# A change to a kernel

A Trainium2 kernel in raw Bass. Each change is traced through the code before it is run; then its result is given, and at the end why.

## The inputs

From the reference program:

~~~python
D_MODEL = 2048
BATCH = 1
SEQ = 256
DEPTH = 2
N_MIXERS = 2
N_ATTN_LAYERS = (DEPTH + 1) // 2
N_CONV_LAYERS = DEPTH // 2
HEAD_DIM = 128
N_HEADS = D_MODEL // HEAD_DIM
N_KV_HEADS = 4
N_REP = N_HEADS // N_KV_HEADS
IDX_HEADS = 16
IDX_DIM = 64
TOPK_MAX = 256
Q_BLOCK = 128
CONV_WIDTH = 3
FFN_HIDDEN = int(math.ceil(8 * D_MODEL / 3 / 256) * 256)
ROPE_THETA = 10000.0
RMS_EPS = 1e-6
Q_COLS = N_HEADS * HEAD_DIM
KV_COLS = N_KV_HEADS * HEAD_DIM
QI_COLS = IDX_HEADS * IDX_DIM
ATTN_IN_COLS = Q_COLS + 2 * KV_COLS + QI_COLS + IDX_DIM + IDX_HEADS
ATTN_SPLITS = (Q_COLS, Q_COLS + KV_COLS, Q_COLS + 2 * KV_COLS,
               Q_COLS + 2 * KV_COLS + QI_COLS, Q_COLS + 2 * KV_COLS + QI_COLS + IDX_DIM)
kernel_name = "hybrid_dsa_shortconv_swiglu"
_drawn_inputs = setup_inputs
def setup_inputs(seed: int = 0) -> dict:
    key = jax.random.key(seed)
    ks = jax.random.split(key, 16)
    f32 = jnp.float32
    def w(k, shape, fan_in):
        return jax.random.normal(k, shape, f32) * (fan_in ** -0.5)
    def gain(k, shape):
        return 1.0 + 0.02 * jax.random.normal(k, shape, f32)
    na, nc = N_ATTN_LAYERS, N_CONV_LAYERS
    return {
        "x": jax.random.normal(ks[0], (BATCH, SEQ, D_MODEL), f32),
        "attn_norm": gain(ks[1], (na, D_MODEL)),
        "attn_w_in": w(ks[2], (na, D_MODEL, ATTN_IN_COLS), D_MODEL),
        "attn_q_norm": gain(ks[3], (na, HEAD_DIM)),
        "attn_k_norm": gain(ks[4], (na, HEAD_DIM)),
        "attn_w_out": w(ks[5], (na, N_HEADS * HEAD_DIM, D_MODEL), N_HEADS * HEAD_DIM),
        "conv_norm": gain(ks[6], (nc, D_MODEL)),
        "conv_w_in": w(ks[7], (nc, D_MODEL, 3 * D_MODEL), D_MODEL),
        "conv_w": w(ks[8], (nc, CONV_WIDTH, D_MODEL), CONV_WIDTH),
        "conv_w_out": w(ks[9], (nc, D_MODEL, D_MODEL), D_MODEL),
        "ffn_norm": gain(ks[10], (DEPTH, D_MODEL)),
        "ffn_w_gate": w(ks[11], (DEPTH, D_MODEL, FFN_HIDDEN), D_MODEL),
        "ffn_w_up": w(ks[12], (DEPTH, D_MODEL, FFN_HIDDEN), D_MODEL),
        "ffn_w_down": w(ks[13], (DEPTH, FFN_HIDDEN, D_MODEL), FFN_HIDDEN),
    }
def setup_inputs(seed=0):
    import zlib
    import numpy as np
    out = dict(_drawn_inputs(seed))
    spreads = {}
    factors = {'attn_q_norm': 8.0, 'attn_k_norm': 8.0, 'conv_norm': 2.828, 'ffn_norm': 3.277}
    for name, (base, spread) in spreads.items():
        noise = np.random.default_rng([zlib.crc32(name.encode()), seed]).standard_normal(out[name].shape)
        drawn = base * np.exp(spread * noise) if base else spread * noise
        out[name] = jnp.asarray(drawn.astype(out[name].dtype))
    for name, factor in factors.items():
        out[name] = (out[name] * factor).astype(out[name].dtype)
    return out
~~~

## The kernel

This version passes the check below. Parts that the changes do not touch are left out, as marked.

~~~python
from contextlib import ExitStack
import numpy as np
import concourse.bass as bass
from concourse import mybir
from concourse.alu_op_type import AluOpType as ALU
ACT = mybir.ActivationFunctionType
F32 = mybir.dt.float32
F32R = mybir.dt.float32r
AX_X = mybir.AxisListType.X
P = 128
TOK = 256
D = 2048
KT = D // P
HEADS, KV, REP, HD = 16, 4, 4, 128
IH, ID = 16, 64
F = 5632
FT = F // P
# ... lines 18 to 20 left out
DEEP = 8
SLOT = 1024
WIDE, NARROW = 512, 256
# ... lines 24 to 30 left out
S_AO = S_QKV + KV * 12
S_GU0 = S_AO + 4 * 8
S_DN0 = S_GU0 + (FT // 4) * 16
S_CV = S_DN0 + 4 * 22
S_CO = S_CV + 4 * 24
S_GU1 = S_CO + 4 * 8
S_DN1 = S_GU1 + (FT // 4) * 16
S_END = S_DN1 + 4 * 22
BLOCKS = FT // 4
def stage_at(n):
    return n % RING if n < S_AO else (n - S_AO) % DEEP
def landed(n, loop_slots=0, i=0):
    if n < S_AO:
        return 16 * (n // RING + 1) + 16 * (loop_slots // RING) * i
    sooner = S_AO // RING if stage_at(n) < RING else 0
    return 16 * (sooner + (n - S_AO) // DEEP + 1) + 16 * (loop_slots // DEEP) * i
def trunk(nc, x, attn_w_in, attn_w_out, conv_w_in, conv_w_out, w_gate, w_up, w_down,
          gains, head_gains, conv_taps, tables, mats, bounds, out):
    with ExitStack() as ctx:
        def sb(name, shape, dt=F32, stack=ctx):
            return stack.enter_context(nc.sbuf_tensor(name, shape, dt))
        def sem(name):
            return ctx.enter_context(nc.semaphore(name))
        stage = sb("stage", [P, DEEP, SLOT])
        w_hi = sb("w_hi", [P, RING, SLOT], F32R)
        w_lo = sb("w_lo", [P, RING, SLOT], F32R)
        xs = sb("xs", [P, KT, 2 * TOK], F32R)
# ... lines 58 to 67 left out
        t_raw = sb("t_raw", [P, 3, WIDE], stack=raw_part)
# ... lines 69 to 76 left out
        t_hi = sb("t_hi", [P, 3, WIDE], F32R, stack=in_ffn)
        t_lo = sb("t_lo", [P, 3, WIDE], F32R, stack=in_ffn)
# ... lines 79 to 117 left out
        part.close()
        whole = ExitStack()
# ... lines 120 to 127 stand in the diff
        b_part = sb("b_part", [P, 4, TOK], stack=conv_part)
        ytap = sb("ytap", [P, 4, TOK], stack=conv_part)
# ... lines 130 to 135 left out
        act_rows, gate_rows, b_rows, junk_rows = (by_rows(buf) for buf in (total, gated, b_part, square))
        scaled = total
        mixed = gated[:, 0:2, :].rearrange("p a (b t) -> p (a b) t", b=2)
        whole_hidden = total[:, 0:2, :]
        mixed_hidden = total[:, 2:4, :].rearrange("p a (b t) -> p (a b) t", b=2)
        sh = xs[:, KT // 2:, :].rearrange("p k (b t) -> p (k b) t", b=2)
        def f32(ap):
            return ap.bitcast(F32)
        ps = ctx.enter_context(nc.psum_tensor("ps", [P, 8, 512], F32))
# ... lines 145 to 152 left out
        loaded = [sem(f"loaded{i}") for i in range(DEEP)]
# ... lines 154 to 160 left out
        xs_ready = sem("xs_ready")
        res_added = sem("res_added")
        x_scaled = sem("x_scaled")
# ... lines 164 to 171 stand in the diff
        whole_made = sem("whole_made")
        rows_in = sem("rows_in")
        hidden_step = sem("hidden_step")
# ... lines 175 to 177 left out
        evicted = sem("evicted")
# ... lines 179 to 246 left out
        conv_step = sem("conv_step")
        conv_mixed_hi = sem("conv_mixed_hi")
# ... lines 249 to 263 left out
        def bcast(ap, tiles):
            return ap.unsqueeze(1).to_broadcast([P, tiles, ap.shape[1]])
# ... lines 266 to 272 left out
        def merged(*steps):
            out = {}
            for part_steps in steps:
                for at, some in part_steps.items():
                    out[at] = out.get(at, []) + some
            return out
        X_BANKS = (2, 6)
        STREAM_BANKS = ((0, 2), (2, 4), (0, 2))
        QI_BANKS = ((0, 2), (2, 4))
# ... lines 282 to 291 stand in the diff
        TAIL_PAIRS = 3
        DOWN_SLOTS = (*((j // 2, j % 2) for j in range(FT - 2 * TAIL_PAIRS)),
                      *((kp, side) for side in range(2) for kp in range(FT // 2 - TAIL_PAIRS, FT // 2)))
        DOWN_EVICTS = 4
        CONV_FORMS = (4, 6, 2)
        FORM_SLOTS = (7, 13, 19, 25, 31)
        TAKE_SLOT = 41
        CONV_UNITS = 4
        LAYER_EVICTS = EVICTS * (BLOCKS + CONV_UNITS) + 2 * DOWN_EVICTS
        LAYER_UNITS = BLOCKS + 2 + CONV_UNITS
        CONV_PAIRS = ((4, 6), *((2, 4, 6),) * (CONV_UNITS - 1))
        CONV_MIXED = sum(map(len, CONV_PAIRS))
        FFN_MIXED, DN_MIXED = len(MIXED_PAIRS), len(DN_PAIRS)
        ALL_FFN_MIXED = (BLOCKS - 1) * FFN_MIXED + len(LAST_MIXED)
        LAYER_MIXED = ALL_FFN_MIXED + 2 * DN_MIXED + CONV_MIXED
        def mixed_of(i):
            return LAST_MIXED if isinstance(i, int) and i == BLOCKS - 1 else MIXED_PAIRS
# ... lines 309 to 316 left out
        def conv_mixed(i):
            return ALL_FFN_MIXED + 2 * DN_MIXED + sum(map(len, CONV_PAIRS[:i]))
        block = ctx.enter_context(nc.Block())
        @block.sync
        def _(sp):
            def load(n, pos, rows_of, width, depth=RING):
# ... lines 323 to 325 left out
                dst = stage[:, pos, 0:k * width].rearrange("p (k n) -> p k n", k=k)
# ... lines 327 to 346 left out
            with sp.Fori(0, KV) as g:
                n = S_QKV + 12 * g
                for s in range(4):
                    rows4 = slice(s * 4 * P, (s + 1) * 4 * P)
                    sp.wait_ge(lo_done, n + s - (RING - 1))
                    dst = stage[:, s, :].rearrange("p (k n) -> p k n", k=4)
                    for side, arrived in ((0, loaded[s]), (1, v_loaded[s])):
                        src = w_in[rows4, D + side * KV * HD:][:, bass.ds(HD * g, HD)]
# ... lines 355 to 403 left out
        def _(pe):
            def stream(n, banks, width, tiles, moving, ready=None, count=P, place=0, after=None,
                       only=None, every=1):
                per = SLOT // width if width >= NARROW else 4
                step = width if width >= NARROW else count
# ... lines 409 to 508 left out
            def score_heads(i):
# ... lines 510 to 513 left out
                for h in range(4):
                    half = slice(ID * (h % 2), ID * (h % 2) + ID)
# ... lines 516 to 609 left out
            last = KV - 1
# ... lines 611 to 619 left out
            def turn_hidden(blocks):
                pe.wait_ge(hid_made, 2 * blocks + 2)
                turn_rows(act_rows, FFN_TURN).then_inc(hid_turned, 1)
            def product(bank, x_of, b_hi, b_lo, start, stop):
                hi, lo = x_of
                pe.matmul(ps[:, bank, :], hi, b_hi, start=start, stop=False)
                pe.matmul(ps[:, bank, :], hi, b_lo, start=False, stop=False)
# ... lines 627 to 632 stand in the diff
                if form == 3:
                    return half(hs, 2 * kp, 1)
                return sh[:, 3 * s + form, 0:P], sh[:, 3 * s + form, P:TOK]
            def half_slot(slot, kk):
                cols = slice(kk * WIDE, (kk + 1) * WIDE)
                return w_hi[:, slot, cols], w_lo[:, slot, cols]
            def plain_slot(n, j, kp, side, pairs, operand, bank_free, p3_done=None):
# ... lines 640 to 650 left out
            def mixed_pair(n, kp, mixed_pairs, count, operand, mixed_operand, bank_free):
                s = mixed_pairs.index(kp)
                first, last = s == 0, s == len(mixed_pairs) - 1
                k1, k2 = 2 * kp, 2 * kp + 1
                g, u = 2 * kp % RING, (2 * kp + 1) % RING
                if first:
                    for bank in (P1, P5):
                        bank_free(bank)
                pe.wait_ge(lo_done, n + 2 * kp + 1)
                product(P1, half(operand, k1, 0), *half_slot(g, 0), first, last)
                product(P2, half(operand, k2, 0), *half_slot(g, 1), False, False).then_inc(slot_used, 1)
                pe.wait_ge(lo_done, n + 2 * kp + 2)
                product(P3, mixed_operand(kp, s, 2), *half_slot(u, 1), False, False)
                product(P5, mixed_operand(kp, s, 0), *half_slot(u, 0), first, last).then_inc(slot_used, 1)
# ... lines 665 to 673 stand in the diff
                    pe.wait_ge(p1_taken, LAYER_UNITS * layer + i + 1)
                else:
                    pe.wait_ge(evicted, ffn_evicts(layer, i) + EVICT_NO[bank])
            def evicted_of_down(layer, u, bank):
                if bank == P1:
                    pe.wait_ge(p1_taken, LAYER_UNITS * layer + BLOCKS + u + 1)
                elif bank in (P5, P6, P7):
                    pe.wait_ge(evicted, down_evicts(layer, u) + EVICT_NO[bank])
# ... lines 682 to 687 left out
            def ffn(layer, first, q):
                def free_at_first(bank):
                    if bank in (P2, P4):
                        pe.wait_ge(res_added, 4 * q - 1)
                    elif bank in (P1, P5):
                        pe.wait_ge(res_added, 4 * q)
                    elif bank in (P6, P7):
                        pe.wait_ge(x_scaled, 16 * layer + 16)
                def body(i, first_time):
                    n = first + 16 * i
                    def free_later(bank):
                        evicted_of_ffn(layer, i - 1, bank)
                        if bank in (P6, P7):
                            pe.wait_ge(hidden_ready, BLOCKS * layer + i)
                    bank_free = free_at_first if first_time else free_later
                    for kp in range(KT // 2):
                        if first_time and kp % 2 == 0:
                            pe.wait_ge(xs_ready, 4 * q + kp // 2 + 1)
                        if kp in mixed_of(i):
                            mixed_pair(n, kp, mixed_of(i), LAYER_MIXED * layer + FFN_MIXED * i, xs, x_mixed, bank_free)
                        else:
                            plain_slot(n, 2 * kp, kp, 0, KT // 2, xs, bank_free)
                            if kp == 1 and first_time:
                                turn_res(q, 3)
                            elif kp == 1:
                                turn_hidden(BLOCKS * layer + i - 1)
                            plain_slot(n, 2 * kp + 1, kp, 1, KT // 2, xs, bank_free)
                body(0, True)
                with pe.Fori(1, BLOCKS - 1) as i:
                    body(i, False)
                body(BLOCKS - 1, False)
            def down(layer, first):
                blocks = BLOCKS * (layer + 1)
                for u in range(2):
                    n = first + FT * u
                    def bank_free(bank):
                        if u:
                            evicted_of_down(layer, 0, bank)
                        else:
                            evicted_of_ffn(layer, BLOCKS - 1, bank)
                        if bank in (P6, P7):
                            if u == 0:
                                pe.wait_ge(hidden_ready, blocks)
                            elif layer == 0:
                                pe.wait_ge(xs_ready, 10)
                    if u == 0:
                        pe.wait_ge(hidden_ready, blocks - 1)
                    for j, (kp, side) in enumerate(DOWN_SLOTS):
                        if kp not in DN_PAIRS:
                            plain_slot(n, j, kp, side, FT // 2, hs, bank_free,
                                       half_made if u and layer and j == FT - 1 else None)
                        elif side == 0:
                            if u == 0:
                                pe.wait_ge(mixed_hidden_ready, DN_MIXED * layer + DN_PAIRS.index(kp) + 1)
                            mixed_pair(n, kp, DN_PAIRS, LAYER_MIXED * layer + ALL_FFN_MIXED + DN_MIXED * u, hs,
                                       hidden_mixed, bank_free)
                        if u == 0 and j == 2:
                            turn_hidden(blocks - 1)
                        if layer == 0 and u and j in (1, 3):
                            turn_res(2, j // 2)
# ... lines 748 to 756 left out
            for i in range(CONV_UNITS):
                n = S_CV + 24 * i
                def bank_free(bank):
                    if i == 0:
                        evicted_of_down(0, 1, bank)
                        if bank in (P6, P7):
                            pe.wait_ge(xs_ready, 12)
# ... lines 764 to 767 left out
                    else:
                        pe.wait_ge(evicted, conv_evicts(i - 1) + EVICT_NO[bank])
                for kp in range(KT // 2):
                    if i == 0 and kp % 2 == 0:
                        pe.wait_ge(xs_ready, 4 * 2 + kp // 2 + 1)
                    if kp in CONV_PAIRS[i]:
                        if i == 0:
# ... lines 775 to 781 stand in the diff
                    if kp < 2 and i == 0:
                        turn_res(2, 2 + kp)
                    elif kp == 0:
                        turn_b(i - 1)
                pe.wait_ge(evicted, conv_evicts(i) + EVICT_NO[P7])
                stream_rows(n + KT, (B_BANK, B_BANK + 1), KT, xs, after={2: [lambda: turn_z(i)]})
# ... lines 788 to 790 left out
            for j in range(4):
                if j == 0:
                    pe.wait_ge(evicted, conv_evicts(CONV_UNITS - 1) + EVICT_NO[P2])
# ... lines 794 to 799 left out
            ffn(1, S_GU1, 3)
            down(1, S_DN1)
        @block.scalar
        def _(act):
            def split(first, slots, per_loop=0, i=0, at=0, after_first=None):
# ... lines 805 to 811 stand in the diff
                        act.wait_ge(slot_used, n - (RING - 1))
                    nc.scalar.activation(w_hi[:, j % RING, :], stage[:, at, :], ACT.Copy).then_inc(hi_done, 1)
            def take_cross(banks, dst, n_done, sem_out, count=P):
                act.wait_ge(slot_used, n_done)
                b0, b1 = banks
                nc.scalar.activation(dst, ps[0:count, b0:b1, TOK:], ACT.Copy).then_inc(sem_out, 1)
# ... lines 818 to 821 left out
            def res_square(q, j):
                act.wait_ge(res_added, 4 * (q - 1) + (2 * (j // 2) + 2 if q == 2 else j + 1))
                act.wait_ge(res_squared, 4 + 8 * (q - 1) + 2 * j)
                for a in range(2):
                    nc.scalar.activation((act_rows if q == 2 else junk_rows)[:, a, :], res[:, a, WIDE * j:WIDE * (j + 1)], ACT.Square,
                                         accum_out=ss[:, q, a, j:j + 1]).then_inc(res_squared, 1)
            def res_high(q, j, bank=TURN_BANK):
                act.wait_ge(res_turned, 4 * q + j + 1)
                for m in range(4):
                    k = 4 * j + m
                    nc.scalar.activation(xs[:, k, 0:TOK], ps[:, bank + m // 2, TOK * (m % 2):TOK * (m % 2 + 1)],
                                         ACT.Copy, scale=gain[:, q, k:k + 1]).then_inc(res_hi, 1)
# ... lines 834 to 840 stand in the diff
                    nc.scalar.activation(scaled[:, m, :], ps[:, FFN_TURN + m // 2, TOK * (m % 2):TOK * (m % 2 + 1)],
# ... lines 842 to 850 stand in the diff
                                     scale=1.0 / D).then_inc(root_taken, 1)
            def steps_between(first, slots, steps, per_loop=0, i=0, at=0):
                for j in range(slots):
                    split(first, 1, per_loop, i, at + j)
                    for step in steps.get(j, ()):
                        step()
            act.dma_start(gain.ap(), gains).then_inc(in_gain, 16)
            act.wait_ge(in_gain, 16)
            for j in range(4):
                res_high(0, j, X_BANKS[j % 2])
                for n in (2 * j, 2 * j + 1):
                    act.wait_ge(loaded[n % RING], 16 * (n // RING + 1))
# ... lines 863 to 865 left out
                    nc.scalar.activation(w_hi[:, n % RING, 0:w], stage[:, n % RING, 0:w], ACT.Copy).then_inc(hi_done, 1)
# ... lines 867 to 947 left out
            def head_steps(p, at):
                steps = ([lambda: qkv_halves(p, 2)], [lambda: root_k(p), lambda: gain_q(p, 1), lambda: values(p)],
# ... lines 950 to 961 left out
            group(0, merged({0: [lambda: relu(1)], 3: [lambda: qi_halves(3)], 4: [lambda: relu(2)]},
                            kv_q01_steps(0), {7: [lambda: relu(3)]}))
            with act.Fori(1, KV) as g:
                group(g, merged(head_steps(g - 1, (1, 3, 5, 8, 11)), kv_q01_steps(g), {11: [lambda: out_high(g - 1)]}))
# ... lines 966 to 980 stand in the diff
                for a in range(2):
                    nc.scalar.activation(gate_rows[:, a, :], gate_rows[:, a, :], ACT.Silu,
                                         scale=rs[:, q, a:a + 1]).then_inc(silu_done, 1)
            def hidden_high(units, fb):
                act.wait_ge(hid_turned, units + 1)
                nc.scalar.activation(hs[:, bass.ds(4 * fb, 4), 0:TOK],
# ... lines 987 to 994 stand in the diff
                    split(first, 1, per_loop, i, j, None if s is None or j % 2 == 0 else count + s + 1)
                    if s is not None and j % 2:
                        if s == 0 and between is not None:
                            between()
                        mixed_high(count + s)
                    for step in steps.get(j, ()):
                        step()
            def ffn(layer, first, q):
                def unit_steps(i):
                    unit = LAYER_UNITS * layer + i
                    count = LAYER_MIXED * layer + FFN_MIXED * i
                    return {0: [lambda: take_p1(unit, first + 16 * i, mixed_of(i), count)], 2: [lambda: silu(layer, i, q)]}
                def unit(i, steps, between=None):
                    unit_slots(first, 16, mixed_of(i), LAYER_MIXED * layer + FFN_MIXED * i, steps, 16, i, between)
                def later_unit(i):
                    unit(i, unit_steps(i - 1), lambda: hidden_high(BLOCKS * layer + i - 1, i - 1))
                last = BLOCKS - 1
                unit(0, merged(norm_steps(q, 3), {10: [lambda: act.wait_ge(rs_ready, q)]}))
                with act.Fori(1, last) as i:
                    later_unit(i)
                later_unit(last)
                return merged(unit_steps(last), {6: [lambda: hidden_high(BLOCKS * layer + last, last)]})
# ... lines 1017 to 1023 left out
            def down(layer, first, before):
                def count(u):
                    return LAYER_MIXED * layer + ALL_FFN_MIXED + DN_MIXED * u
                def take(u):
                    return lambda: take_p1(LAYER_UNITS * layer + BLOCKS + u, first + FT * u, DN_PAIRS, count(u))
                forms = {at: [lambda s=s: hidden_forms_high(layer, s)] for s, at in enumerate(FORM_SLOTS)}
                unit_slots(first, FT, DN_PAIRS, count(0), merged(before, forms, {TAKE_SLOT: [take(0)]}))
                unit_slots(first + FT, FT, DN_PAIRS, count(1),
                           merged({TAKE_SLOT: [take(1)]}, {} if layer else two_norm_steps(0)))
                return merged(two_norm_steps(2), {9: [lambda: take_root(2)]})
# ... lines 1034 to 1037 left out
            def c_scale(i):
                act.wait_ge(evicted, conv_evicts(i) + EVICT_NO[P4])
                for a in range(2):
                    nc.scalar.activation(gate_rows[:, a, :], gate_rows[:, a, :], ACT.Copy,
                                         scale=rs[:, 2, a:a + 1]).then_inc(c_taken, 1)
# ... lines 1043 to 1049 stand in the diff
                    act.wait_ge(b_turned, i)
                for a in range(2):
                    nc.scalar.activation(b_rows[:, a, :], ps[:, B_BANK + a, :], ACT.Copy,
                                         scale=rs[:, 2, a:a + 1]).then_inc(b_taken, 1)
            def z_copy(i):
# ... lines 1055 to 1057 left out
                nc.scalar.activation(z[:, :, 2:TOK + 2],
                                     ps[:, TURN_BANK:TURN_BANK + 2, :].rearrange("p b (m t) -> p (b m) t", m=2),
                                     ACT.Copy).then_inc(z_copied, 1)
            def y_high(i):
                act.wait_ge(y_done, i + 1)
                nc.scalar.activation(hs[:, 4 * i:4 * i + 4, 0:TOK], y_full[:, :, :], ACT.Copy).then_inc(y_hi, 1)
            def b_steps(i):
                return {3: [lambda: b_take(i)], 6: [lambda: y_high(i)]}
            def conv(before):
                forms = {at: [lambda s=s: conv_forms_high(s, CONV_FORMS[s])] for s, at in enumerate((8, 10, 22))}
# ... lines 1068 to 1084 left out
        def _(dve):
# ... lines 1086 to 1107 left out
            def res_low(q, j, bank=TURN_BANK):
                for m in range(4):
                    k = 4 * j + m
                    dve.wait_ge(res_hi, 8 * q + 4 * j + 2 * (m // 2) + 2)
                    ins = nc.vector.scalar_tensor_tensor(
                        xs[:, k, TOK:], ps[:, bank + m // 2, TOK * (m % 2):TOK * (m % 2 + 1)], gain[:, q, k:k + 1],
                        f32(xs[:, k, 0:TOK]), ALU.mult, ALU.subtract)
                ins.then_inc(xs_ready, 1)
            def forms_low(q, j):
                dve.wait_ge(x_hi, 4 * (q // 2) + j + 1)
# ... lines 1118 to 1128 stand in the diff
                dve.wait_ge(mixed_step, step + 1)
# ... lines 1130 to 1140 stand in the diff
                dve.wait_ge(slot_used, n_done)
                b = ROW_BANKS[j % 2][0]
                now = res[:, :, WIDE * j:WIDE * (j + 1)]
                tt(now, now, ps[:, b:b + 2, :], ALU.add).then_inc(res_added, 1)
            def ss_sum(q):
                dve.wait_ge(res_squared, 4 + 8 * q)
                nc.vector.tensor_reduce(ssum[:, q, :], ss[:, q, :, :], AX_X, ALU.add).then_inc(ss_summed, 1)
            def rs_step(q):
                dve.wait_ge(root_taken, q)
# ... lines 1150 to 1157 stand in the diff
            def project(first, q, tiles, before):
                slots = tiles // 2
# ... lines 1160 to 1164 left out
            for j in range(4):
                res_low(0, j, X_BANKS[j % 2])
                for n in (2 * j, 2 * j + 1):
                    dve.wait_ge(hi_done, n + 1)
                    p, w = n % RING, START_WIDTHS[n % 2]
                    tt(w_lo[:, p, 0:w], stage[:, p, 0:w], f32(w_hi[:, p, 0:w]), ALU.subtract).then_inc(lo_done, 1)
            dve.wait_ge(in_small, 80)
            def ki_sum():
                dve.wait_ge(ki_cross, 1)
                tt(kiwi[0:80, :], ps[0:80, 4, 0:TOK], cross[0:80, 0, :], ALU.add).then_inc(qi_summed, 1)
# ... lines 1175 to 1297 left out
            def head_steps(p, at):
                steps = ([lambda: qkv_sum(p, 2)], [lambda: rope_k(p), lambda: sin_q(p, 0)],
# ... lines 1300 to 1314 left out
            steps_between(S_QKV + 12, 12, merged(
                kv_q01_steps(1), head_steps(0, (1, 3, 5, 6, 8, 11)),
                {2: [lambda: top_rounds((4, 5))], 4: [lambda: top_rounds((6,))],
                 5: [lambda: top_rounds((7,)), make_mask]}))
# ... lines 1319 to 1334 stand in the diff
            def take_up(at, n):
                dve.wait_ge(slot_used, n + KT)
                tt(act_rows, act_rows, ps[:, P3:P8 + 1, :], ALU.add).then_inc(evicted, 1)
                dve.wait_ge(evicted, at + 6)
            def hid(units, q):
                for a in range(2):
                    dve.wait_ge(silu_done, 2 * units + a + 1)
                    nc.vector.scalar_tensor_tensor(act_rows[:, a, :], act_rows[:, a, :], rs[:, q, a:a + 1],
                                                   gate_rows[:, a, :], ALU.mult, ALU.mult).then_inc(hid_made, 1)
            def hidden_low(units, fb):
                dve.wait_ge(hidden_hi, units + 1)
                tiles = bass.ds(4 * fb, 4)
# ... lines 1347 to 1368 stand in the diff
                    if s is not None and j % 2 == 0:
                        if s == 0 and ahead is not None:
                            ahead()
                        mix_weights(first, i, j, count + s)
# ... lines 1373 to 1379 left out
            def ffn(layer, first, q, before):
                done = BLOCKS * layer
                def unit_steps(i):
                    n = first + 16 * i
                    unit = LAYER_UNITS * layer + i
                    at = ffn_evicts(layer, i)
                    return {0: [lambda: take_mixed(unit, LAYER_MIXED * layer + FFN_MIXED * i + len(mixed_of(i)), at),
                                lambda: take_gate(n)],
                            1: [lambda: take_up(at, n)],
                            3: [lambda: hid(done + i, q)]}
                def unit(i, steps, ahead, between=None):
                    unit_slots(first, 16, mixed_of(i), LAYER_MIXED * layer + FFN_MIXED * i, steps, 16, i, ahead, between)
                def later_unit(i):
                    unit(i, unit_steps(i - 1), lambda: dve.wait_ge(hid_made, 2 * (done + i)),
                         lambda: hidden_low(done + i - 1, i - 1))
                last = BLOCKS - 1
                unit(0, before, lambda: dve.wait_ge(res_squared, 4 + 8 * q))
                with dve.Fori(1, last) as i:
                    later_unit(i)
                later_unit(last)
                return merged(unit_steps(last), {6: [lambda: hidden_low(done + last, last)]})
            def mix_hidden(layer, s):
                done = DN_MIXED * layer + s
                k1 = 2 * DN_PAIRS[s]
                dve.wait_ge(hid_turned, BLOCKS * (layer + 1))
                if done:
                    dve.wait_ge(mixed_hidden_ready, done)
                tt(whole_hidden, f32(hs[:, k1:k1 + 2, 0:TOK]), f32(hs[:, k1:k1 + 2, TOK:]), ALU.add).then_inc(whole_made, 1)
                dve.wait_ge(whole_made, done + 1)
                a11, a21 = (whole_hidden[:, 0, a * P:(a + 1) * P] for a in range(2))
                a12, a22 = (whole_hidden[:, 1, a * P:(a + 1) * P] for a in range(2))
                tt(mixed_hidden[:, 0, :], a21, a22, ALU.add).then_inc(hidden_step, 1)
                dve.wait_ge(hidden_step, 4 * done + 1)
# ... lines 1413 to 1419 stand in the diff
                tt(sh[:, 3 * s:3 * s + 3, P:TOK], mixed_hidden[:, 0:3, :], f32(sh[:, 3 * s:3 * s + 3, 0:P]), ALU.subtract)
                tt(hs[:, k1, TOK + P:], mixed_hidden[:, 3, :], f32(hs[:, k1, P:TOK]),
                   ALU.subtract).then_inc(mixed_hidden_ready, 1)
            def down(layer, first, before):
                done = LAYER_MIXED * layer + ALL_FFN_MIXED
# ... lines 1425 to 1431 left out
                def add_rows(u):
                    dve.wait_ge(evicted, down_evicts(layer, u) + DOWN_EVICTS)
                    for side, rows in enumerate((gate_rows, act_rows)):
                        tt(columns(u, side), columns(u, side), rows, ALU.add).then_inc(rows_in, 1)
# ... lines 1436 to 1446 left out
                forms = merged({at: [lambda s=s: mix_hidden(layer, s)] for s, at in enumerate(FORM_SLOTS)},
# ... lines 1448 to 1461 left out
            def z_mult(i):
                dve.wait_ge(c_taken, 2 * i + 2)
                for a in range(2):
                    nc.vector.scalar_tensor_tensor(act_rows[:, a, :], act_rows[:, a, :], rs[:, 2, a:a + 1],
                                                   gate_rows[:, a, :], ALU.mult, ALU.mult).then_inc(z_made, 1)
            def mix_conv(s, kp):
                k1 = 2 * kp
                dve.wait_ge(res_squared, 4 + 8 + 8)
                dve.wait_ge(xs_ready, 4 * 2 + kp // 2 + 1)
# ... lines 1471 to 1474 left out
                tt(whole_hidden, f32(xs[:, k1:k1 + 2, 0:TOK]), f32(xs[:, k1:k1 + 2, TOK:]), ALU.add).then_inc(conv_whole, 1)
                dve.wait_ge(conv_whole, s + 1)
                a11, a21 = (whole_hidden[:, 0, a * P:(a + 1) * P] for a in range(2))
                a12, a22 = (whole_hidden[:, 1, a * P:(a + 1) * P] for a in range(2))
                tt(mixed_hidden[:, 0, :], a21, a22, ALU.add).then_inc(conv_step, 1)
                dve.wait_ge(conv_step, 4 * s + 1)
# ... lines 1481 to 1490 stand in the diff
                if i == 0 and t == 0:
                    dve.wait_ge(zeros_set, 1)
                for m in range(4):
                    tap = taps[:, t, 4 * i + m:4 * i + m + 1]
                    src = z[:, m, t:t + TOK]
                    if t == 0:
                        ins = nc.vector.tensor_scalar(ytap[:, m, :], src, tap, None, ALU.mult)
                    else:
                        dve.wait_ge(tap_step, 12 * i + 4 * t + m - 3)
                        ins = nc.vector.scalar_tensor_tensor(ytap[:, m, :], src, tap, ytap[:, m, :],
                                                             ALU.mult, ALU.add)
                    ins.then_inc(tap_step, 1)
# ... lines 1503 to 1519 left out
            def conv(before):
                forms = merged({at: [lambda s=s: mix_conv(s, CONV_FORMS[s])] for s, at in enumerate((7, 9, 21))},
# ... lines 1522 to 1545 left out
        def _(pool):
# ... lines 1547 to 1549 left out
            def cos_products(g):
                pool.wait_ge(k_gained, g + 1)
                if not isinstance(g, int):
                    pool.wait_ge(s_made, 2 * g)
                nc.gpsimd.tensor_tensor(kr[:, :], k_gn[:, :], COS_H, ALU.mult).then_inc(k_cos, 1)
                pool.wait_ge(q_gained, 2 * g + 2)
                nc.gpsimd.tensor_tensor(qr[:, :, :], gated[:, :, :], bcast(COS_H, 4), ALU.mult).then_inc(q_cos, 1)
# ... lines 1557 to 1562 stand in the diff
    for at, dim in ((0, HD), (2, ID)):
        inv = np.float32(1.0) / np.float32(10000.0) ** (np.arange(0, dim, 2, dtype=np.float32) / np.float32(dim))
# ... lines 1565 to 1616 left out
~~~

## The check

Each version is built for the chip and then run in the instruction-level simulator with its race detector on. The run must end, and the outputs must be finite and agree with the reference within bounds. A version can fail by a data race, a semaphore race, a deadlock, NaN or inf, wrong values, a read of memory that it has not written, or a refusal by the build. The simulator fills memory that was never written with NaN and refuses most reads of bytes that still belong to an earlier tile.

## Change 1, to the kernel above

~~~diff
--- before.py
+++ after.py
@@ -120,8 +120,8 @@
         hs = sb("hs", [P, FT, 2 * TOK], F32R, stack=whole)
         whole.close()
         tail_part = ExitStack()
-        sb("hs_but_six_tiles", [P, FT - 6, 2 * TOK], F32R, stack=tail_part)
-        sx = sb("sx", [P, 3, 4, TOK], F32R, stack=tail_part)
+        sb("hs_but_last_blocks", [P, FT - 8, 2 * TOK], F32R, stack=tail_part)
+        sx = sb("sx", [P, 4, 4, TOK], F32R, stack=tail_part)
         tail_part.close()
         conv_part = ExitStack()
         sb("conv_outputs", [P, KT, 2 * TOK], F32R, stack=conv_part)
@@ -164,8 +164,9 @@
         x_hi = sem("x_hi")
         mixed_step = sem("mixed_step")
         mixed_hi = sem("mixed_hi")
+        mixed_read = sem("mixed_read")
         t_step = sem("t_step")
-        t_first = sem("t_first")
+        u1_added = sem("u1_added")
         t_high = sem("t_high")
         t_ready = sem("t_ready")
         t_used = sem("t_used")
@@ -282,10 +283,11 @@
         START_WIDTHS = (4 * (ID + IH), SLOT)
         ROW_BANKS = ((2, 3), (0, 1))
         P1, P2, P3, P4, P5, P6, P7, P8 = 0, 2, 4, 3, 1, 6, 7, 5
-        MIXED_PAIRS = (2, 4, 6)
-        LAST_MIXED = (2, 6)
-        FORM_PLACE = {4: 0, 2: 1, 6: 2}
-        MIXED_K = tuple(2 * kp for kp in MIXED_PAIRS)
+        MIXED_PAIRS = (2, 3, 5, 6)
+        LAST_MIXED = (2, 5)
+        FORM_PLACE = {3: 0, 6: 1, 2: 2, 5: 3}
+        CONV_PLACE = {4: 0, 2: 1, 6: 2}
+        MIXED_BY_CHUNK = tuple(tuple(kp for kp in MIXED_PAIRS if kp // 2 == j) for j in range(4))
         EVICTS = 6
         EVICT_NO = {P6: 1, P7: 2, P5: 4, P2: 5, P4: 5, P3: 6, P8: 6}
         DN_PAIRS = (6, 9, 12, 15, 18)
@@ -627,6 +629,8 @@
                 return pe.matmul(ps[:, bank, :], lo, b_hi, start=False, stop=stop)
             def half(operand, k, a):
                 return operand[:, k, a * P:(a + 1) * P], operand[:, k, TOK + a * P:TOK + (a + 1) * P]
+            def conv_x_mixed(kp, s, form):
+                return sx[:, CONV_PLACE[kp], form, 0:P], sx[:, CONV_PLACE[kp], form, P:TOK]
             def x_mixed(kp, s, form):
                 return sx[:, FORM_PLACE[kp], form, 0:P], sx[:, FORM_PLACE[kp], form, P:TOK]
             def hidden_mixed(kp, s, form):
@@ -665,9 +669,10 @@
                 if first:
                     bank_free(P6)
                     bank_free(P7)
-                pe.wait_ge(t_ready, count + s + 1)
-                product(P6, mixed_operand(kp, s, 1), t_hi[:, 1, :], t_lo[:, 1, :], first, last)
-                product(P4, half(operand, k2, 1), t_hi[:, 2, :], t_lo[:, 2, :], False, False)
+                pe.wait_ge(t_ready, 2 * (count + s) + 1)
+                product(P6, mixed_operand(kp, s, 1), t_hi[:, 2, :], t_lo[:, 2, :], first, last).then_inc(t_used, 1)
+                pe.wait_ge(t_ready, 2 * (count + s) + 2)
+                product(P4, half(operand, k2, 1), t_hi[:, 1, :], t_lo[:, 1, :], False, False)
                 product(P7, mixed_operand(kp, s, 3), t_hi[:, 0, :], t_lo[:, 0, :], first, last).then_inc(t_used, 1)
             def evicted_of_ffn(layer, i, bank):
                 if bank == P1:
@@ -775,7 +780,7 @@
                             pe.wait_ge(conv_mixed_ready, CONV_PAIRS[0].index(kp) + 1)
                         elif i == 1:
                             pe.wait_ge(conv_mixed_ready, 3)
-                        mixed_pair(n, kp, CONV_PAIRS[i], conv_mixed(i), xs, x_mixed, bank_free)
+                        mixed_pair(n, kp, CONV_PAIRS[i], conv_mixed(i), xs, conv_x_mixed, bank_free)
                         continue
                     for side in range(2):
                         plain_slot(n, 2 * kp + side, kp, side, KT // 2, xs, bank_free)
@@ -805,7 +810,7 @@
                 for j in range(at, at + slots):
                     n = first + per_loop * i + j
                     if after_first is not None:
-                        act.wait_ge(t_first, after_first)
+                        act.wait_ge(u1_added, 16 * after_first)
                     at = stage_at(first + j)
                     act.wait_ge(loaded[at], landed(first + j, per_loop, i))
                     if first + j >= RING:
@@ -834,7 +839,7 @@
             def forms_high(q, j):
                 done = 4 * (q // 2) + j
                 act.wait_ge(res_turned, 4 * q + j + 1)
-                act.wait_ge(mixed_step, 4 * (FFN_MIXED * (q // 2) + max(j - 1, 0)))
+                act.wait_ge(mixed_step, 4 * (FFN_MIXED * (q // 2) + sum(map(len, MIXED_BY_CHUNK[:j]))))
                 act.wait_ge(xs_ready, 4 * q + j)
                 for m in range(4):
                     k = 4 * j + m
@@ -842,9 +847,9 @@
                                          ACT.Copy, scale=gain[:, q, k:k + 1]).then_inc(x_scaled, 1)
                 act.wait_ge(x_scaled, 4 * done + 4)
                 nc.scalar.activation(xs[:, 4 * j:4 * j + 4, 0:TOK], scaled[:, :, :], ACT.Copy).then_inc(x_hi, 1)
-            def mixed_x_high(q, j):
-                act.wait_ge(mixed_step, 4 * (FFN_MIXED * (q // 2) + j))
-                nc.scalar.activation(sx[:, FORM_PLACE[MIXED_PAIRS[j - 1]], :, 0:P], mixed, ACT.Copy).then_inc(mixed_hi, 1)
+            def mixed_x_high(q, kp):
+                act.wait_ge(mixed_step, 4 * (FFN_MIXED * (q // 2) + MIXED_PAIRS.index(kp) + 1))
+                nc.scalar.activation(sx[:, FORM_PLACE[kp], :, 0:P], mixed, ACT.Copy).then_inc(mixed_hi, 1)
             def take_root(q):
                 act.wait_ge(ss_summed, q)
                 nc.scalar.activation(root[:, q, :], ssum[:, q, :], ACT.Sqrt, bias=eps[:, 0:1],
@@ -966,15 +971,15 @@
             last_head_steps = merged(head_steps(KV - 1, (1, 1, 2, 5, 7)), {7: [lambda: out_high(KV - 1)]})
             def norm_steps(q, j):
                 steps = {4: [lambda: res_square(q, j)], 6: [lambda: forms_high(q, j)]}
-                if j:
-                    steps = merged(steps, {7: [lambda: mixed_x_high(q, j)]})
+                forms = [lambda kp=kp: mixed_x_high(q, kp) for kp in MIXED_BY_CHUNK[j]]
+                steps = merged(steps, {8 if j == 3 else 7: forms})
                 return steps if j < 3 else merged(steps, {9: [lambda: take_root(q)]})
             def two_norm_steps(j):
                 return {4: [lambda: res_square(2, j)], 5: [lambda: res_high(2, j, FFN_TURN)],
                         6: [lambda: res_square(2, j + 1)], 7: [lambda: res_high(2, j + 1, FFN_TURN)]}
             def take_p1(unit, n, mixed_pairs, count):
                 act.wait_ge(slot_used, n + 2 * mixed_pairs[-1] + 1)
-                act.wait_ge(t_ready, count + len(mixed_pairs))
+                act.wait_ge(t_ready, 2 * (count + len(mixed_pairs)))
                 nc.scalar.activation(gate_rows[:, 0, :], ps[:, P1, :], ACT.Copy).then_inc(p1_taken, 1)
             def silu(layer, i, q):
                 act.wait_ge(evicted, ffn_evicts(layer, i) + EVICT_NO[P4])
@@ -987,8 +992,14 @@
                                      ps[:, FFN_TURN:FFN_TURN + 2, :].rearrange("p b (m t) -> p (b m) t", m=2),
                                      ACT.Copy).then_inc(hidden_hi, 1)
             def mixed_high(count):
-                act.wait_ge(t_step, 3 * count + 3)
-                nc.scalar.activation(t_hi[:, :, :], t_raw[:, :, :], ACT.Copy).then_inc(t_high, 1)
+                act.wait_ge(t_step, 2 * count + 1)
+                if not isinstance(count, int) or count:
+                    act.wait_ge(t_used, 2 * count - 1)
+                nc.scalar.activation(t_hi[:, 2, :], t_raw[:, 2, :], ACT.Copy).then_inc(t_high, 1)
+                act.wait_ge(t_step, 2 * count + 2)
+                if not isinstance(count, int) or count:
+                    act.wait_ge(t_used, 2 * count)
+                nc.scalar.activation(t_hi[:, 0:2, :], t_raw[:, 0:2, :], ACT.Copy).then_inc(t_high, 1)
             def unit_slots(first, slots, mixed_pairs, count, steps, per_loop=0, i=0, between=None):
                 for j in range(slots):
                     s = mixed_pairs.index(j // 2) if j // 2 in mixed_pairs else None
@@ -1043,7 +1054,7 @@
             def conv_forms_high(s, kp):
                 act.wait_ge(slot_used, S_CV)
                 act.wait_ge(conv_step, 4 * s + 4)
-                nc.scalar.activation(sx[:, FORM_PLACE[kp], :, 0:P], mixed_hidden, ACT.Copy).then_inc(conv_mixed_hi, 1)
+                nc.scalar.activation(sx[:, CONV_PLACE[kp], :, 0:P], mixed_hidden, ACT.Copy).then_inc(conv_mixed_hi, 1)
             def b_take(i):
                 act.wait_ge(slot_used, S_CV + 24 * i + 24)
                 if i:
@@ -1118,11 +1129,14 @@
                 ins = tt(xs[:, 4 * j:4 * j + 4, TOK:], scaled[:, :, :], f32(xs[:, 4 * j:4 * j + 4, 0:TOK]), ALU.subtract)
                 if j == 0:
                     ins.then_inc(xs_ready, 1)
-            def mix_x(q, j):
+            def mix_x(q, kp):
+                s, j = MIXED_PAIRS.index(kp), kp // 2
                 if j == 3:
-                    dve.wait_ge(t_ready, LAYER_MIXED * (q // 2) + 1)
-                m1 = MIXED_K[j - 1] % 4
-                step = 4 * (FFN_MIXED * (q // 2) + j - 1)
+                    dve.wait_ge(t_ready, 2 * (LAYER_MIXED * (q // 2) + 2))
+                elif kp != MIXED_BY_CHUNK[j][0]:
+                    dve.wait_ge(mixed_read, q // 2 + 1)
+                m1 = 2 * kp % 4
+                step = 4 * (FFN_MIXED * (q // 2) + s)
                 a11, a21 = (scaled[:, m1, a * P:(a + 1) * P] for a in range(2))
                 a12, a22 = (scaled[:, m1 + 1, a * P:(a + 1) * P] for a in range(2))
                 tt(mixed[:, 0, :], a21, a22, ALU.add).then_inc(mixed_step, 1)
@@ -1130,11 +1144,13 @@
                 tt(mixed[:, 1, :], mixed[:, 0, :], a11, ALU.subtract).then_inc(mixed_step, 1)
                 dve.wait_ge(mixed_step, step + 2)
                 tt(mixed[:, 2, :], a12, mixed[:, 1, :], ALU.subtract).then_inc(mixed_step, 1)
-                tt(mixed[:, 3, :], a11, a21, ALU.subtract).then_inc(mixed_step, 1)
-            def mixed_x_low(q, j):
-                dve.wait_ge(mixed_hi, FFN_MIXED * (q // 2) + j)
-                at = FORM_PLACE[MIXED_PAIRS[j - 1]]
-                tt(sx[:, at, :, P:TOK], mixed, f32(sx[:, at, :, 0:P]), ALU.subtract).then_inc(xs_ready, 1)
+                tt(mixed[:, 3, :], a21, a11, ALU.subtract).then_inc(mixed_step, 1)
+            def mixed_x_low(q, kp):
+                s, j = MIXED_PAIRS.index(kp), kp // 2
+                dve.wait_ge(mixed_hi, FFN_MIXED * (q // 2) + s + 1)
+                at = FORM_PLACE[kp]
+                ins = tt(sx[:, at, :, P:TOK], mixed, f32(sx[:, at, :, 0:P]), ALU.subtract)
+                ins.then_inc(xs_ready if kp == MIXED_BY_CHUNK[j][-1] else mixed_read, 1)
                 if j == 3:
                     dve.wait_ge(xs_ready, 4 * q + 4)
             def res_add(q, j, n_done):
@@ -1150,8 +1166,10 @@
                 nc.vector.reciprocal(rs[:, q, :], root[:, q, :]).then_inc(rs_ready, 1)
             def norm_steps(q, j, n_done):
                 steps = {3: [lambda: res_add(q, j, n_done)], 6: [lambda: forms_low(q, j)]}
-                if j:
-                    steps = merged(steps, {6: [lambda: mix_x(q, j)], 7: [lambda: mixed_x_low(q, j)]})
+                for kp in MIXED_BY_CHUNK[j]:
+                    at = 7 if j == 3 or kp != MIXED_BY_CHUNK[j][0] else 6
+                    steps = merged(steps, {at: [lambda kp=kp: mix_x(q, kp)]},
+                                   {8 if j == 3 else 7: [lambda kp=kp: mixed_x_low(q, kp)]})
                 if j < 3:
                     return steps
                 return merged(steps, {8: [lambda: ss_sum(q)], 10: [lambda: rs_step(q)]})
@@ -1319,16 +1337,16 @@
             with dve.Fori(2, KV) as g:
                 steps_between(S_QKV, 12, merged(kv_q01_steps(g), head_steps(g - 1, (1, 3, 5, 6, 8, 11))), 12, g)
             last_head_steps = head_steps(KV - 1, (1, 1, 1, 5, 5, 7))
-            def add_in(dst, bank, src, count):
-                tt(dst, ps[:, bank, :], src, ALU.add).then_inc(evicted, 1)
+            def add_in(dst, bank, src, count, op=ALU.add):
+                tt(dst, ps[:, bank, :], src, op).then_inc(evicted, 1)
                 dve.wait_ge(evicted, count)
             def take_mixed(unit, count, at):
-                dve.wait_ge(t_used, count)
+                dve.wait_ge(t_used, 2 * count)
                 dve.wait_ge(p1_taken, unit + 1)
                 add_in(act_rows[:, 0, :], P6, gate_rows[:, 0, :], at + 1)
                 add_in(gate_rows[:, 1, :], P7, act_rows[:, 0, :], at + 2)
-                add_in(act_rows[:, 1, :], P5, gate_rows[:, 1, :], at + 3)
-                add_in(act_rows[:, 0, :], P5, act_rows[:, 0, :], at + 4)
+                add_in(act_rows[:, 1, :], P5, gate_rows[:, 1, :], at + 3, ALU.subtract)
+                add_in(act_rows[:, 0, :], P5, act_rows[:, 0, :], at + 4, ALU.subtract)
             def take_gate(n):
                 dve.wait_ge(slot_used, n + KT - 1)
                 tt(gate_rows, gate_rows, ps[:, P2:P4 + 1, :], ALU.add).then_inc(evicted, 1)
@@ -1347,22 +1365,20 @@
                 tt(hs[:, tiles, TOK:], ps[:, FFN_TURN:FFN_TURN + 2, :].rearrange("p b (m t) -> p (b m) t", m=2),
                    f32(hs[:, tiles, 0:TOK]), ALU.subtract).then_inc(hidden_ready, 1)
             def mix_weights(first, i, j, count):
-                for jj in (j, j + 1):
-                    dve.wait_ge(loaded[stage_at(first + jj)], landed(first + jj, 16, i))
+                dve.wait_ge(loaded[stage_at(first + j)], landed(first + j, 16, i))
+                dve.wait_ge(u1_added, 16 * (count + 1))
+                left = stage[:, stage_at(first + j), :].rearrange("p (k n) -> p k n", k=2)
+                u1, b22 = (stage[:, stage_at(first + j + 1), k * WIDE:(k + 1) * WIDE] for k in range(2))
                 if not isinstance(count, int) or count:
-                    dve.wait_ge(t_used, count)
-                b11, b21 = (stage[:, stage_at(first + j), k * WIDE:(k + 1) * WIDE] for k in range(2))
-                b12, b22 = (stage[:, stage_at(first + j + 1), k * WIDE:(k + 1) * WIDE] for k in range(2))
-                t3, t2, t4 = (t_raw[:, form, :] for form in range(3))
-                tt(t3, b22, b12, ALU.subtract).then_inc(t_step, 1)
-                tt(b12, b12, b11, ALU.subtract).then_inc(t_first, 1)
-                dve.wait_ge(t_first, count + 1)
-                tt(t2, b22, b12, ALU.subtract).then_inc(t_step, 1)
-                dve.wait_ge(t_step, 3 * count + 2)
-                tt(t4, b21, t2, ALU.subtract).then_inc(t_step, 1)
+                    dve.wait_ge(t_ready, 2 * count)
+                tt(t_raw[:, 2, :], u1, b22, ALU.subtract).then_inc(t_step, 1)
+                dve.wait_ge(t_step, 2 * count + 1)
+                tt(t_raw[:, 0:2, :], left, bcast(t_raw[:, 2, :], 2), ALU.subtract).then_inc(t_step, 1)
             def mixed_low(count):
-                dve.wait_ge(t_high, count + 1)
-                tt(t_lo[:, :, :], t_raw[:, :, :], f32(t_hi[:, :, :]), ALU.subtract).then_inc(t_ready, 1)
+                dve.wait_ge(t_high, 2 * count + 1)
+                tt(t_lo[:, 2, :], t_raw[:, 2, :], f32(t_hi[:, 2, :]), ALU.subtract).then_inc(t_ready, 1)
+                dve.wait_ge(t_high, 2 * count + 2)
+                tt(t_lo[:, 0:2, :], t_raw[:, 0:2, :], f32(t_hi[:, 0:2, :]), ALU.subtract).then_inc(t_ready, 1)
             def unit_slots(first, slots, mixed_pairs, count, steps, per_loop=0, i=0, ahead=None, between=None):
                 for j in range(slots):
                     s = mixed_pairs.index(j // 2) if j // 2 in mixed_pairs else None
@@ -1413,7 +1429,7 @@
                 tt(mixed_hidden[:, 1, :], mixed_hidden[:, 0, :], a11, ALU.subtract).then_inc(hidden_step, 1)
                 dve.wait_ge(hidden_step, 4 * done + 2)
                 tt(mixed_hidden[:, 2, :], a12, mixed_hidden[:, 1, :], ALU.subtract).then_inc(hidden_step, 1)
-                tt(mixed_hidden[:, 3, :], a11, a21, ALU.subtract).then_inc(hidden_step, 1)
+                tt(mixed_hidden[:, 3, :], a21, a11, ALU.subtract).then_inc(hidden_step, 1)
             def mixed_hidden_low(layer, s):
                 k1 = 2 * DN_PAIRS[s]
                 dve.wait_ge(mixed_hidden_hi, 2 * (DN_MIXED * layer + s) + 2)
@@ -1481,10 +1497,10 @@
                 tt(mixed_hidden[:, 1, :], mixed_hidden[:, 0, :], a11, ALU.subtract).then_inc(conv_step, 1)
                 dve.wait_ge(conv_step, 4 * s + 2)
                 tt(mixed_hidden[:, 2, :], a12, mixed_hidden[:, 1, :], ALU.subtract).then_inc(conv_step, 1)
-                tt(mixed_hidden[:, 3, :], a11, a21, ALU.subtract).then_inc(conv_step, 1)
+                tt(mixed_hidden[:, 3, :], a21, a11, ALU.subtract).then_inc(conv_step, 1)
             def conv_forms_low(s, kp):
                 dve.wait_ge(conv_mixed_hi, s + 1)
-                at = FORM_PLACE[kp]
+                at = CONV_PLACE[kp]
                 tt(sx[:, at, :, P:TOK], mixed_hidden, f32(sx[:, at, :, 0:P]), ALU.subtract).then_inc(conv_mixed_ready, 1)
             def conv_taps(i, t):
                 dve.wait_ge(z_copied, i + 1)
@@ -1557,6 +1573,37 @@
             cos_products(0)
             with pool.Fori(1, KV) as g:
                 cos_products(g)
+            def add_b11(n, j, loop_slots, i, b11, count):
+                at = stage_at(n + j)
+                if not isinstance(count, int) or count:
+                    pool.wait_ge(u1_added, 16 * count)
+                pool.wait_ge(loaded[at], landed(n + j, loop_slots, i))
+                pool.dma_start(stage[:, at, 0:WIDE], b11, accum_op=ALU.add).then_inc(u1_added, 16)
+            def ffn(layer, first):
+                def unit(i):
+                    for s, kp in enumerate(mixed_of(i)):
+                        k1 = slice(2 * kp * P, (2 * kp + 1) * P)
+                        add_b11(first, 2 * kp + 1, 16, i, w_gate[layer][k1, :][:, bass.ds(WIDE * i, WIDE)],
+                                LAYER_MIXED * layer + FFN_MIXED * i + s)
+                unit(0)
+                with pool.Fori(1, BLOCKS - 1) as i:
+                    unit(i)
+                unit(BLOCKS - 1)
+            def down(layer, first):
+                for u in range(2):
+                    for s, kp in enumerate(DN_PAIRS):
+                        k1 = slice(2 * kp * P, (2 * kp + 1) * P)
+                        add_b11(first + FT * u, 2 * kp + 1, 0, 0, w_down[layer][k1, 2 * WIDE * u:2 * WIDE * u + WIDE],
+                                LAYER_MIXED * layer + ALL_FFN_MIXED + DN_MIXED * u + s)
+            ffn(0, S_GU0)
+            down(0, S_DN0)
+            for i in range(CONV_UNITS):
+                for s, kp in enumerate(CONV_PAIRS[i]):
+                    k1 = slice(2 * kp * P, (2 * kp + 1) * P)
+                    add_b11(S_CV + 24 * i, 2 * kp + 1, 0, 0, conv_w_in[k1, D + WIDE * i:D + WIDE * (i + 1)],
+                            conv_mixed(i) + s)
+            ffn(1, S_GU1)
+            down(1, S_DN1)
 def shape_constants():
     tables = np.zeros((P, 4, TOK), np.float32)
     pos = np.arange(TOK, dtype=np.float32)
~~~

### Trace

1. Hunks in order.
- `sx` grows to four places over hs tiles 36 to 43.
- Semaphores: `t_first` goes; `mixed_read` and `u1_added` come.
- `MIXED_PAIRS` becomes (2,3,5,6), `LAST_MIXED` (2,5); new `FORM_PLACE`, `CONV_PLACE`, `MIXED_BY_CHUNK`.
- PE: `mixed_pair` waits on `t_ready` twice, increments `t_used` twice, swaps t forms 1 and 2; conv uses `conv_x_mixed`.
- ACT: `split` waits on `u1_added`; `forms_high`, `mixed_x_high`, `norm_steps`, `take_p1`, `mixed_high` get new counts.
- DVE: `mix_x`, `mixed_x_low`, `norm_steps`, `add_in`, `take_mixed`, `mix_weights`, `mixed_low`; the sign of form 3 in three places.
- Pool: accumulating DMAs add b11 into the first half of each mixed odd stage slot.

2. Space. `FT - 8` tiles of 512 plus 4·4·256 = 4096 words (8 tiles) ends exactly where `hs` ends, so the total does not grow.

3. Algebra. After the DMA the slot half holds U = b11+b12. `t_raw[2]` = U−b22 = T2. `left` − T2 gives `t_raw[0]` = b22−b12 and `t_raw[1]` = b21−T2. Products: P6 = S2·T2, P7 = (a21−a11)(b22−b12), P5 = S1·U, P3 = S4·b22, P4 = a22·(b21−T2).
With the second column of B negated this is the old scheme: U2 = P1+P6, U3 = U2+P7, C21 = U3+P4, C12 = P5−U2+P3, C22 = P5−U3. A check on a11·b12 in C12: S2 holds −a11, S4 holds +a11, S1 none. P1−part gives −a11·b11; −P6 gives +a11(b11+b12−b22); P3 gives +a11·b22. The sum is a11·b12, as wanted.

4. Do the evictions use that sign? `tt(dst, ps[:, bank, :], src, op)` with subtract is PSUM minus src: `act_rows[:,1]` = P5−U3 and `act_rows[:,0]` = P5−U2. `take_up` then adds banks 4 and 5. Form 3 is negated in `mix_x`, `mix_hidden` and `mix_conv` alike, so all three users agree.

5. Form indices. PE uses `t_hi[:, 2, :]` for P6 (T2), 1 for P4, 0 for P7. These match `t_raw`.

6. Does the DMA add the right b11? FFN: gate rows of tile 2kp, columns `WIDE * i`; side 0 is gate. Down: columns 1024u to 1024u+512, side 0; DN pairs stop at 18, below 19, so in `DOWN_SLOTS` j = 2kp+side. Conv: columns D+512i; `c_scale` scales `gate_rows`, so side 0 is C, consistent. The load lines and the rank of `conv_w_in` in the call are left out, so that indexing cannot be closed.

7. Order of the DMA. The pool waits `loaded[at]` at `landed(n + j, ...)`, the formula DVE uses. For i = 1, slot 5, the target is the i = 0 value plus 32, that is, two refills more. The Trainium skill, on DMA, says an accumulate reads its destination and writes it later, unprotected against another access. Who else touches those bytes? ACT's `split` waits `16 * after_first` = 16(count+s+1), `mix_weights` waits 16(count+1), and the SP refill follows `lo_done` in the existing scheme, behind both. The bytes are fenced.

8. Can partial increments of two adds mix? `pool.wait_ge(u1_added, 16 * count)` keeps one in flight. Counts: FFN 10·4+2 = 42, down 10, conv 2+9 = 11, layer 63. The pool's running index equals the ACT and DVE count at every place: last FFN block starts at 40, down at 42 and 47, conv at 52, layer 1 at 63. No gap or repeat appears.

9. The `t` buffers, whose old `t_used` wait in `mix_weights` is gone. For count c > 0, `t_raw` is rewritten after `t_ready` 2c, hence after both lows and both ACT reads. `t_hi[2]` waits `t_used` 2c−1, P6 of pair c−1; `t_hi[0:2]` waits 2c, its P7, and matmuls complete in program order, so P4 is done. `t_lo` follows `t_high` 2c+1 and 2c+2, which carry those waits. At c = 0 there is no earlier pair whose t forms could still be read.

10. Norm chunks. `MIXED_BY_CHUNK` = ((), (2,3), (5,), (6,)). Chunk 1 on DVE: slot 6 `mix_x(2)`; slot 7 low(2), mix(3), low(3). mix(3) waits `mixed_read` 1 (2 for q = 3), raised by low(2) after ACT's read. `xs_ready` gets one increment per chunk: 4. `forms_high` waits `mixed_step` 4·(0,0,2,3), so `scaled` is not overwritten early. `m1` is 0, 2, 2, 0: right. PE waits `xs_ready` 4q+2 at kp 2, which also covers pair 3; 4q+3 at kp 4 covers 5; 4q+4 covers 6.

11. First FFN unit: a cycle? PE's pair 2 needs banks P6 and P7, freed by `x_scaled` 16, which ACT raises at step 6 after `turn_res(q, 3)` at kp 1. ACT in slot 7 then waits `t_used` 1 and 2 for pair 2, which needs `t_ready` 1 and 2 from slot 5 and `lo_done` through slot 5. Those already exist, so PE advances, ACT gives `t_high` 3 and 4, DVE gives `t_ready` 4, and `mix_x(6)` at step 7 proceeds. This needs `mixed_low` before the steps of slot 7 on DVE; those lines are left out, and ACT's printed twin has that order. `mixed_x_low(6)` at slot 8 precedes the next `t_raw` write at slot 10.

12. hs over sx. Hidden block 9 writes tiles 36 to 39, places 0 and 1 (pairs 3 and 6), during unit 10. Unit 10 reads only pairs 2 and 5, places 2 and 3 (tiles 40 to 43). `hid_turned` for block 9 comes from PE after body 9, so the older reads are over. Block 10 is turned in `down`, after body 10.

13. Conv places occupy tiles 36 to 41, written after `slot_used` S_CV, when down 0 is finished; conv outputs and the printed part buffers start at tile 0 and tile 16. In the first layer tiles 36 and 37 are newly written in chunk 1, during the output projection. Which attention buffers lie beneath is left out, so this overlap stays open without evidence of a fault.

14. Legality. An accumulating DMA must be issued from GpSimd, and it is; both sides are fp32 with 2 KiB runs. The broadcast source is [P,2,512] against a like `left`. `take_p1` and `take_mixed` doubled their counts with the increments.

15. Weighing. No printed line fails. The riskiest new access is the in-place accumulate, closed by `act.wait_ge(u1_added, 16 * after_first)` and `dve.wait_ge(u1_added, 16 * (count + 1))`. Residual risk lies in the unseen memory under tiles 36 and 37 and the left-out DVE slot order. The forecast is a pass.

Verdict before the run: it passes the check (chance of passing: 71 in 100).

### Result

The version passed the check. It also gave the right result on a Trainium2 chip.

## Why change 1 passed

A near version deadlocked:

~~~text
DeadlockException: Deadlock detected!
simulate(): machine quiescent with 53 timeline(s) still parked — deadlock:
  core 0 I-10261: parked on SemWait { wait: SyncWait { sync_type: semaphore, id: 129, ant_name: Some("mixed_step"), wait_mode: sem_ge_imm, wait_value: Some(24), wait_reg: None }, receive_overhead_ns: 8 }
  core 0 I-13219: parked on SemWait { wait: SyncWait { sync_type: semaphore, id: 131, ant_name: Some("mixed_read"), wait_mode: sem_ge_imm, wait_value: Some(3), wait_reg: None }, receive_overhead_ns: 7 }
[cut]
~~~

From that version to this one:

~~~diff
--- before.py
+++ after.py
@@ -1135,5 +1135,5 @@
                     dve.wait_ge(t_ready, 2 * (LAYER_MIXED * (q // 2) + 2))
                 elif kp != MIXED_BY_CHUNK[j][0]:
-                    dve.wait_ge(mixed_read, 2 * (q // 2) + 1)
+                    dve.wait_ge(mixed_read, q // 2 + 1)
                 m1 = 2 * kp % 4
                 step = 4 * (FFN_MIXED * (q // 2) + s)
~~~

The easiest place to break is the new `mixed_read` count in `mix_x`. `mixed` is one buffer, and chunk 1 now forms two pairs in it, 2 then 3. So `mix_x` for pair 3 must wait until `mixed_x_low` for pair 2 has read it.

`ins.then_inc(xs_ready if kp == MIXED_BY_CHUNK[j][-1] else mixed_read, 1)` raises `mixed_read` only for a pair that is not its chunk's last. With chunks (), (2, 3), (5,) and (6,) that is pair 2 alone, once per layer. The totals are 1 for q = 1 and 2 for q = 3, which is what `dve.wait_ge(mixed_read, q // 2 + 1)` asks.

The near version asked `2 * (q // 2) + 1`: 1 for q = 1, which is met, then 3 for q = 3, where the count stops at 2. The message shows `mixed_read` parked at 3. `mixed_step` is parked at 24: pair 2 of the second layer brings it to 20, and pair 3's forms would bring 24. The waiter is likely `mixed_x_high(3, 3)`, since 4·(4 + 1 + 1) = 24. The rule is that a wait target must not exceed the increments that can be made without passing that wait; it comes from the code, and the message confirms it.

The trace in hindsight. Step 10 decided it: "mix(3) waits `mixed_read` 1 (2 for q = 3), raised by low(2)" is exactly the count the near version got wrong. 

Steps 6, 7, 11 and 13 leaned on left-out lines: how `conv_w_in` is indexed, the SP refill's wait, the order of `mixed_low` and slot 7's steps on DVE, and what lies under hs tiles 36 and 37. The simulator run settles these for the check, and the chip's result was right too. Step 15 called the in-place accumulate the riskiest access; its `u1_added` waits do close that one, but the near version broke on `mixed_read`.

To carry over. When a change gives one stage of a repeated phase a second use of a scratch buffer under a new semaphore, count that semaphore's increments per phase from the branch that raises it, and check the wait's value in the second phase as well as the first.
